# A change to a kernel

A Trainium2 kernel in raw Bass. Each change is traced through the code before it is run; then its result is given, and at the end why.

## The inputs

From the reference program:

~~~python
D_MODEL = 1024
BATCH = 1
SEQ = 1024
DEPTH = 1
DEC_BATCH = 8
DEC_SEQ = 1
PAST_LEN = 2048
PAGE_SIZE = 128
RW_HEADS = 8
RW_HEAD = 64
RW_WIDTH = RW_HEADS * RW_HEAD
DECAY_LORA = 64
AAA_LORA = 64
GATE_LORA = 128
RW_COLS = 3 * RW_WIDTH + DECAY_LORA + AAA_LORA + GATE_LORA
RW_GN_EPS = 1e-5 * RW_HEAD * RW_HEAD
DA_HEADS = 4
DA_QK = 64
DA_V = 2 * DA_QK
DA_QK_WIDTH = 2 * DA_HEADS * DA_QK
DA_V_WIDTH = DA_HEADS * DA_V
DA_COLS = 2 * DA_QK_WIDTH + DA_V_WIDTH
GATE_COLS = 2 * D_MODEL
IN_COLS = RW_COLS + DA_COLS + GATE_COLS
D_FF = 128 * ((8 * D_MODEL // 3 + 127) // 128)
ROPE_THETA = 10000.0
Q_BLOCK = 128
NORM_EPS = 1e-6
F32 = jnp.float32
kernel_name = "rwkv7_diffattn_macaron_hybrid_step"
~~~

The reference program's inputs, by name, type and shape:

~~~text
x_prompt: float32 [1, 1024, 1024]
x_sample: float32 [8, 1, 1024]
cache_k: float32 [1, 160, 128, 8, 64]
cache_v: float32 [1, 160, 128, 4, 128]
state_wkv: float32 [1, 8, 8, 64, 64]
state_shift: float32 [1, 8, 1792]
page_table: int32 [8, 16]
ffn1_norm: float32 [1, 1024]
ffn1_up: float32 [1, 1024, 5632]
ffn1_down: float32 [1, 2816, 1024]
mix_norm: float32 [1, 1024]
w_in: float32 [1, 1024, 5376]
gate_bias: float32 [1, 2048]
rw_mu: float32 [1, 1792]
rw_w0: float32 [1, 512]
rw_w2: float32 [1, 64, 512]
rw_a0: float32 [1, 512]
rw_a2: float32 [1, 64, 512]
rw_g2: float32 [1, 128, 512]
rw_k_k: float32 [1, 512]
rw_k_a: float32 [1, 512]
rw_r_k: float32 [1, 8, 64]
rw_ln_w: float32 [1, 512]
rw_ln_b: float32 [1, 512]
da_lq1: float32 [1, 64]
da_lk1: float32 [1, 64]
da_lq2: float32 [1, 64]
da_lk2: float32 [1, 64]
da_subln: float32 [1, 512]
w_proj_a: float32 [1, 512, 1024]
w_proj_b: float32 [1, 512, 1024]
w_out: float32 [1, 1024, 1024]
ffn2_norm: float32 [1, 1024]
ffn2_up: float32 [1, 1024, 5632]
ffn2_down: float32 [1, 2816, 1024]
final_norm: float32 [1024]
~~~

## The kernel

This version passes the check below. Parts that the changes do not touch are left out, as marked.

~~~python
import concourse.bass as bass
from concourse import mybir
from concourse.alu_op_type import AluOpType as ALU
from contextlib import ExitStack
import math
import numpy as np
F32 = mybir.dt.float32
F32R = mybir.dt.float32r
I32 = mybir.dt.int32
ACT = mybir.ActivationFunctionType
AX = mybir.AxisListType.X
ds = bass.ds
P = 128
D = 1024
KT = D // P
# ... lines 16 to 18 left out
NCH = 3
# ... lines 20 to 23 left out
RW_COLS = 3 * RW + 256
ZT = RW_COLS // P
HP = 4
QT0, VT0, GT0 = ZT, ZT + 2 * HP, ZT + 3 * HP
GT = 2 * KT
C = 128
NC = NP // C
# ... lines 31 to 39 left out
LEVELS = 5
# ... lines 41 to 59 left out
def shape_constants():
# ... lines 61 to 78 left out
    put("pair_st", ((s // 2 == t // 2) & (s < t)) * 1.0)
    for l in range(LEVELS):
        half = 2 << l
        put(f"level{l}", ((s // (2 * half) == t // (2 * half)) & (s // half % 2 == 0) & (t // half % 2 == 1)) * 1.0)
# ... lines 83 to 89 left out
UNITS = ZT + GT
# ... lines 91 to 93 left out
SIDE = sorted([(1, 3, "rows", 0, 0), (1, 4, "rows", 1, 0), (2, 1, "self", 0, 0), (15, 3, "z_rows", 0, 0)]
              + [(HALF_OF[4 * b], 6, "q", b, 0) for b in range(NS)]
              + [(u + part, 1 + 3 * j, ("w", "a", "kk", "back")[part], h, j)
                 for h, u in enumerate(PREP_AT) for part in range(4) for j in range(1 if part == 2 else 3)])
NSIDE = len(SIDE)
SIDE_AT = {}
for _i, _piece in enumerate(SIDE):
    SIDE_AT[_piece[2:]] = _i + 1
LINES = [
# ... lines 103 to 111 left out
    [("x_moved0", 9), ("kv_moved0", 8), ("probs_made", 64), ("ck_t1_moved", NC * LEVELS)],
    [("x_moved1", 9), ("kv_moved1", 8), ("w_moved", 32), ("y_root", 1)],
    [("x_high", 9), ("side_moved", NSIDE), ("o_moved", 32), ("ck_tok_moved", 24), ("ya_high", NCH)],
    [("x_squared", 9), ("lam_exp", 1), ("z_act", 2), ("s_exp", 2), ("osum_moved", NS), ("ck_r_moved", NC), ("yb_high", NCH)],
    [("rstd_moved", 3), ("kk_scaled", HP), ("o_sq", 1), ("ck_u_moved", 2 * NC), ("merge_high", KT)],
    [("kk_sq", HP), ("ck_y_out", NC), ("y_moved1", 4)], [("ck_lo_moved", NC), ("o_root", 1)],
    [("tok_clear", 1), ("par_moved", 2), ("lam_prod", 1), ("x_scaled", 9), ("rope_done", 8), ("z_place", ZT), ("neg_max", 64),
     ("ck_lt", NC), ("yb_full", NCH), ("merge_full", KT), ("y_moved0", 5)],
    [("x_low", 9), ("vsam_made", HP), ("z_last", ZT), ("w_ready", 32), ("ck_aka", NC), ("yb_split", NCH),
     ("merged", KT)],
    [("ksam_made", 1), ("s_self_prod", 1), ("s_max_part", 1), ("s_shifted", 2), ("s_sum_part", 1),
# ... lines 123 to 129 stand in the diff
     ("o_sums", 1), ("ck_dy", NC * LEVELS), ("wkv_trans", 1), ("y_parts", 4 * NCH), ("tok_summed", 1)],
    [("side_made", NSIDE), ("w_trans_lo", 32), ("ck_tok", 24)],
    [("w_trans_hi", 16), ("ck_t1", NC * LEVELS)],
    [("o_done", 32), ("ck_dx", NC * (LEVELS - 1)), ("merge_a", KT)],
    [("value_used", 32), ("ck_r", NC)], [("osum_trans", NS), ("ck_u", 16)],
    [("z_diff", ZT), ("ck_mask", NC * LEVELS)], [("b_made", HP), ("ck_at", NC)], [("kp_made", HP), ("ck_bt", NC)],
# ... lines 136 to 160 left out
    def at(self, name, n):
        return self[name], n + self.base.get(name, 0)
def build(nc, A):
    ctx = ExitStack()
    with ctx:
        ev = Events(nc, ctx)
# ... lines 167 to 169 left out
        def at(name, cols, offset=None, dt=F32):
            if offset is None:
                offset = place[0]
                place[0] = (place[0] + cols * 4 + 31) // 32 * 32
            return nc.alloc_sbuf_tensor_at(name, [P, cols], dt, offset=offset)
# ... lines 175 to 179 left out
        def tiles(name, first, n, dt=F32):
# ... lines 181 to 205 left out
        def K(name, n=None):
            width = n or dict(CONST_COLS)[name]
            first = CONST_AT[name]
            if first >= CONST_AT[LOOP_CONSTS]:
                first -= CONST_AT[LOOP_CONSTS]
                return masks[:, first:first + width]
            return const[:, first:first + width]
# ... lines 213 to 273 left out
        aka, akr, arb = [both_heads(C) for _ in range(3)]
        Xs, Ys, btm = [[both_heads(64) for _ in range(2)] for _ in range(3)]
        bts, kts = [[per_head(C) for _ in range(2)] for _ in range(2)]
        LT, LO, T1s, Rs, Us = [both_heads(64) for _ in range(5)]
        vtok, ktok, btok, Pinv = [per_head(C) for _ in range(4)]
# ... lines 279 to 306 left out
        PS = ctx.enter_context(nc.psum_tensor("ps", [P, 8, 512], F32))
# ... lines 308 to 311 left out
        def ps4(bank, first=0, n=64):
# ... lines 313 to 360 left out
        def over_heads(a):
            return a.unsqueeze(1).broadcast_to([a.shape[0], HP, a.shape[1]])
        def over_blocks(a):
            return a.unsqueeze(1).broadcast_to([a.shape[0], 2 * HP, a.shape[1]])
        def over_both(a):
            return a.unsqueeze(1).unsqueeze(1).broadcast_to([a.shape[0], 2, HP, a.shape[1]])
        def heads8(a):
            return a.rearrange("p x h n -> p (x h) n")
        halves = (slice(0, 64), slice(64, 128))
# ... lines 370 to 372 left out
        def settle(eng):
            if eng is nc.scalar:
                nc.scalar.activation(idle[:, 0:1], idle[:, 1:2], ACT.Copy)
            else:
                nc.gpsimd.tensor_tensor(idle[:, 2:3], idle[:, 1:2], idle[:, 1:2], ALU.add)
            eng.drain()
        STEPS = 8 * HP
        FILL_STEP = [s for s in range(HP, STEPS - 2) for _ in range(2 if s in (17, 19, 22, 25, 26, 28) else 1)]
        def level(c, l):
            return c * LEVELS + l + 1
        def by_head(bank):
# ... lines 384 to 391 stand in the diff
        DS_PS, Y_PS = ps4(3), ps4(4, 0, C)
        FIRST = 4 * HP
        def score_at(step, m):
            return m * 512 + step % 2 * 1024 if step < FIRST else m * 1024
        VIEW_SC = SC.rearrange("p (b g m) -> p b g m", b=NS, g=PAGES)
# ... lines 397 to 399 left out
        def _(sp):
# ... lines 401 to 437 left out
            for n in range(UNITS + 2):
                if n < UNITS:
                    m = Z_ORDER[n] if n < ZT else GT0 + n - ZT
# ... lines 441 to 494 left out
        def _(pool):
# ... lines 496 to 513 left out
            for h in range(HP):
                pool.wait_ge(*ev.at("rope_done", HP + h + 1))
                pool.dma_start(k_save[h], Kr[:, h, :]).then_inc(ev["k_saved"], 16)
                for half in range(2):
                    pool.wait_ge(*ev.at(f"kv_moved{half}", h + 1))
                    pool.dma_start(rows4("k_prompt", half, h), kst[half]).then_inc(ev[f"k_stored{half}"], 16)
            for half in range(2):
                pool.wait_ge(*ev.at(f"kv_moved{half}", 2 * HP))
                pool.dma_start(A["v_prompt"][0, 0, half * 512:half * 512 + 512].rearrange("(t p) h d -> p t (h d)", p=P),
                               Vtok[:, 4 * half:4 * half + 4, :]).then_inc(ev["v_stored"], 16)
# ... lines 524 to 526 left out
            def spill_z(n):
# ... lines 528 to 530 left out
                pool.wait_ge(*ev.at("z_mixed", n + 1))
# ... lines 532 to 535 left out
            for n in range(UNITS):
# ... lines 537 to 544 left out
                if n >= ZT:
                    pool.wait_ge(*ev.at(f"gate_made{s}", p - ZPAIRS + 1))
                    pool.dma_start(g_save[n - ZT], T[:, s, :]).then_inc(ev[f"gate_saved{s}"], 16)
                for h in range(HP):
                    if PREP_AT[h] + 4 == n:
                        pool.wait_ge(*ev.at("cum_made", 2 * h + 2))
                        pool.dma_start(cum_save[h], cum).then_inc(ev["prep_stored"], 16)
                        pool.wait_ge(*ev.at("kk_made", h + 1))
# ... lines 553 to 560 left out
                if n == 16:
                    pool.wait_ge(*ev.at("side_moved", SIDE_AT["z_rows", 0, 0]))
                    pool.dma_start(A["shift_prompt"][0].rearrange("b (m p) -> (b m) p", p=P), zrow[0:ZT, :])\
                        .then_inc(ev["z_rows_stored"], 16)
                    pool.dma_start(A["shift_sample"][0].rearrange("b (m p) -> (b m) p", p=P), zrow[ZT:9 * ZT, :])\
# ... lines 566 to 572 left out
            pool.wait_ge(*ev.at("z_stored0", 16 * ring_before(ZT)))
            pool.wait_ge(*ev.at("z_stored1", 16 * ring_before(ZT + 1)))
# ... lines 575 to 598 left out
            def mask(c, l):
                n = c * LEVELS + l
                if n >= 2:
                    pool.wait_ge(*ev.at("ck_t1", n - 1))
                nc.gpsimd.tensor_tensor(heads8(btm[n % 2]), heads8(LT), over_blocks(K(f"level{l}")), ALU.mult)\
                    .then_inc(ev["ck_mask"], 1)
            def first_masks(c):
                pool.wait_ge(*ev.at("ck_lt", c + 1))
                mask(c, 0)
# ... lines 608 to 615 stand in the diff
                pool.wait_ge(*ev.at(done, 16 * HP))
            pool.wait_ge(*ev.at("masks_loaded", 16))
            pool.wait_ge(*ev.at("w_trans_lo", STEPS - 1))
            pool.wait_ge(*ev.at("w_trans_hi", STEPS - 1 - 4 * HP))
            pool.wait_ge(*ev.at("value_used", 4 * NS))
# ... lines 621 to 644 left out
            pool.wait_ge(*ev.at("ya_split", NCH))
# ... lines 646 to 656 left out
            pool.wait_ge(*ev.at("yb_split", NCH))
# ... lines 658 to 666 left out
        def _(act):
            sc = nc.scalar
            def split(s, c):
                act.wait_ge(*ev.at(f"w_loaded{s}", (c + 1) * 32))
                act.wait_ge(*ev.at(f"unit_done{s}", c))
                sc.activation(whi[s], stg[s], ACT.Copy).then_inc(ev[f"w_high{s}"], 1)
# ... lines 673 to 676 left out
            for t in range(10):
                n = P if t < 8 else NS
                if t < 9:
                    for half in range(2):
                        act.wait_ge(*ev.at("x_trans", 2 * t + half + 1))
                        sc.activation(X[:, 4 * half:4 * half + 4, t * P:t * P + n],
                                      PS[:, 6 + half, 0:4 * n].rearrange("p (k n) -> p k n", k=4), ACT.Copy)\
                            .then_inc(ev[f"x_moved{half}"], 1)
                if t:
                    b = slice((t - 1) * P, (t - 1) * P + (P if t < 9 else NS))
                    act.wait_ge(*ev.at("x_scaled", t))
                    sc.activation(H[0][:, :, b], turned(t - 1), ACT.Copy).then_inc(ev["x_high"], 1)
# ... lines 689 to 700 left out
            for half in range(2):
                sc.activation(rstd[:, 512 * half:512 * half + 512], PS[:, 6 + half, :], ACT.Copy).then_inc(ev["rstd_moved"], 1)
            act.wait_ge(*ev.at("rstd_rows", 2))
            sc.activation(rstd[:, NP:NT], PS[:, 6, 0:NS], ACT.Copy).then_inc(ev["rstd_moved"], 1)
            def x_final(m, k, c):
                name, acc = NORMS[m]
                act.wait_ge(*ev.at(f"psum_free{k % 2}", c + 1))
                if m < 2:
                    sc.activation(H[0][:, k, :], X[:, k, :], ACT.Copy, scale=param(name, k)).then_inc(ev["h_high"], 1)
# ... lines 710 to 712 left out
                if m == 2:
                    sc.activation(X[:, k, :], X[:, k, :], ACT.Copy, scale=param(name, k)).then_inc(ev["y_scaled"], 1)
# ... lines 715 to 718 left out
            def ffn(first, pairs, m):
                for gi, (j0, n) in enumerate(GROUPS):
                    def up(i, head=False):
# ... lines 722 to 731 left out
                        sc.activation(flat(G[0][:, ds(i, 1), :]), T[:, 1, :], ACT.Copy).then_inc(ev["ff_high"], 1)
# ... lines 733 to 750 left out
            def move_rows(i):
                for half in range(2):
                    act.wait_ge(*ev.at("kv_trans", 2 * i + half + 1))
                    if i < HP:
                        if i:
                            act.wait_ge(*ev.at(f"k_stored{half}", 16 * i))
# ... lines 757 to 759 left out
                    sc.activation(dst, PS[:, 6 + half, :].rearrange("p (t n) -> p t n", t=4), ACT.Copy)\
                        .then_inc(ev[f"kv_moved{half}"], 1)
# ... lines 762 to 770 left out
            def side_move(i, k, kind, a, j):
                act.wait_ge(*ev.at("side_made", i + 1))
                src, third = PS[:, 6 + i % 2, :], slice(j * CH, (j + 1) * CH)
                if kind == "rows":
                    sc.activation(srows[0:NS, 512 * a:512 * a + 512], src[0:NS], ACT.Copy).then_inc(ev["side_moved"], 1)
                if kind == "q":
                    if a >= 2:
                        act.wait_ge(*ev.at("k_used1", 2 * (a - 1)))
                    sc.activation(qrow[a % 2], src, ACT.Copy).then_inc(ev["side_moved"], 1)
# ... lines 780 to 784 left out
                if kind == "z_rows":
                    act.wait_ge(*ev.at("z_stored0", 16 * ring_before(ZT)))
                    sc.activation(zrow[0:9 * ZT, :], src[0:9 * ZT, 0:P], ACT.Copy).then_inc(ev["side_moved"], 1)
# ... lines 788 to 798 left out
                if kind == "back":
                    now = slice(3 * j * P, 3 * j * P + 3 * P if j < 2 else NT)
                    sc.activation(fac[:, now], src[:, 0:now.stop - now.start], ACT.Copy).then_inc(ev["side_moved"], 1)
            def squares(h):
                if h:
                    act.wait_ge(*ev.at("prep_stored", 4 * 16 * h))
                act.wait_ge(*ev.at("z_mixed", 2 + h + 1))
                sc.activation(kkh, kf[:, h, :], ACT.Copy, scale=param("rw_k_k", h)).then_inc(ev["kk_scaled"], 1)
# ... lines 807 to 816 left out
            def factors(h):
                act.wait_ge(*ev.at("kk_made", h + 1))
# ... lines 819 to 823 left out
            for n in range(UNITS):
# ... lines 825 to 827 left out
                if n == 2:
                    act.wait_ge(*ev.at("z_mixed", 2))
# ... lines 830 to 847 left out
            sc.activation(wsam, wsam, ACT.Exp, scale=LOGDECAY).then_inc(ev["w_sample"], 1)
            sc.activation(span, span, ACT.Exp, scale=LOGDECAY).then_inc(ev["ck_span"], 1)
            def sample_exp():
                act.wait_ge(*ev.at("s_shifted", 2))
                sc.activation(SC, SC, ACT.Exp, scale=SCALE).then_inc(ev["s_exp"], 1)
                sc.activation(sexp, sself, ACT.Exp, scale=SCALE).then_inc(ev["s_exp"], 1)
            def probs(step):
# ... lines 855 to 859 left out
                for m in range(2):
                    act.wait_ge(*ev.at("neg_max", 2 * step + m + 1))
                    b = score_at(step, m)
                    sc.activation(pr[:, s, m, 0:n], PSf[:, b:b + n], ACT.Exp,
                                  bias=small[:, 16 + 4 * s + m:17 + 4 * s + m], scale=SCALE,
                                  accum_out=small[:, 18 + 4 * s + m:19 + 4 * s + m]).then_inc(ev["probs_made"], 1)
            def decays(c):
# ... lines 867 to 869 left out
                for h in range(HP):
                    last = sc.activation(Pb[:, h, :], CUMX[h][:, c, :], ACT.Exp, scale=LOGDECAY)
                last.then_inc(ev["ck_p"], 1)
                for h in range(HP):
                    last = sc.activation(Pinv[:, h, :], CUMX[h][:, c, 1:C + 1], ACT.Exp, scale=-LOGDECAY)
                last.then_inc(ev["ck_p"], 1)
            probs(0)
            for step in range(STEPS):
# ... lines 878 to 884 left out
                sc.activation(wT[s][:, 0:n], PSf[:, 4 * 512:4 * 512 + n], ACT.Copy).then_inc(ev["w_moved"], 1)
# ... lines 886 to 893 left out
                sc.activation(Q[:, step % HP, qi * P:(qi + 1) * P], PS[:, 6, 0:P], ACT.Copy)
                if step and step % HP == 0:
                    sc.activation(rmix[:, (qi - 1) * P:qi * P], PS[:, 6, P:2 * P], ACT.Copy, scale=1.0 / P).then_inc(ev["o_rows"], 1)
                if step == STEPS - 1:
                    sc.activation(rmix[0:96, qi * P:NP], PS[0:96, 6, P:2 * P], ACT.Copy, scale=1.0 / P)
# ... lines 899 to 901 left out
                for b in range(NS):
                    if FILL_STEP[4 * b + 3] == step:
                        act.wait_ge(*ev.at("value_used", 4 * b + 4))
                        sc.activation(osum, PS[:, 7, :], ACT.Copy).then_inc(ev["osum_moved"], 1)
            def move(c, k, dst):
                act.wait_ge(*ev.at("ck_tok", 3 * c + k + 1))
# ... lines 908 to 918 stand in the diff
            act.wait_ge(*ev.at("o_sums", 1))
            sc.activation(rmix[96:P, NP - P:NP], PS[96:P, 3, 0:P], ACT.Copy, scale=1.0 / P)
            sc.activation(rmix[:, NP:NT], PS[:, 3, P:P + NS], ACT.Copy, scale=1.0 / P).then_inc(ev["o_rows"], 1)
            for c in range(NC + 1):
                p = c - 1
                if c < NC:
                    t1_move(c, 0)
                if c:
                    act.wait_ge(*ev.at("ck_r", p + 1))
                    sc.activation(Rs, R_PS, ACT.Copy).then_inc(ev["ck_r_moved"], 1)
                    if c == NC:
                        act.wait_ge(*ev.at("y_sample_in", 1))
                        sc.activation(Bf[:, :, NP:NT], CUM[:, :, NP:NT], ACT.Square).then_inc(ev["y_sample_sq"], 1)
                    solution(p, 0)
# ... lines 933 to 939 stand in the diff
                    t1_move(c, 2)
                if c:
                    act.wait_ge(*ev.at("ck_y", p + 1))
                    sc.activation(CUM[:, :, p * C:(p + 1) * C], Y_PS, ACT.Copy)
                    sc.activation(Bf[:, :, p * C:(p + 1) * C], Y_PS, ACT.Square).then_inc(ev["ck_y_out"], 1)
                if c < NC:
                    t1_move(c, 3)
                    move(c, 0, vtok)
# ... lines 948 to 956 left out
            for j in range(NCH):
                b = third_of(j)
                act.wait_ge(*ev.at("y_used", 2 * NCH + j + 1))
                sc.activation(YA[0][:, :, b], CUM[:, :, b], ACT.Copy).then_inc(ev["ya_high"], 1)
            act.wait_ge(*ev.at("wkv_stored", 16))
            for j in range(NCH):
                b = third_of(j)
                act.wait_ge(*ev.at("yb_full", j + 1))
                sc.activation(YB[0][:, :, b], ybonus[:, :, b], ACT.Copy).then_inc(ev["yb_high"], 1)
            split(0, AT_MERGE)
            def merge(i, end):
                for s in range(2):
# ... lines 969 to 971 left out
                    sc.activation(flat(M[0][:, ds(i * 2 + s, 1), :]), T[:, 0, :], ACT.Copy).then_inc(ev["merge_high"], 1)
# ... lines 973 to 980 left out
            for t in range(1, 9, 2):
# ... lines 982 to 985 left out
                sc.activation(yout[t % 4], PSf[:, b:b + 1024], ACT.Copy, scale=tok[:, t:t + 1]).then_inc(ev["y_moved1"], 1)
        @block.vector
        def _(dve):
            ev.prime(dve, "vector")
            v = nc.vector
            def in_turn(instruction):
                dve.drain()
# ... lines 993 to 999 left out
            in_turn(v.tensor_copy(zshift, PS[:, 5, P:P + NS * ZT].rearrange("p (b m) -> p b m", m=ZT)).then_inc(ev["par_moved"], 1))
# ... lines 1001 to 1018 left out
            in_turn(v.tensor_scalar(tok, tok, 1.0 / D, EPS, ALU.mult, ALU.add).then_inc(ev["tok_mean"], 1))
# ... lines 1020 to 1022 left out
            def x_final(m, k):
# ... lines 1024 to 1029 left out
                if k:
                    in_turn(v.tensor_tensor(acc, acc, T[:, k % 2, :], ALU.add).then_inc(ev["sq_added"], 1))
            def norm_end(m):
                acc = NORMS[m][1]
                dve.wait_ge(*ev.at("sq_summed", m + 1))
                in_turn(v.tensor_scalar(ch3(acc), dense[1], 1.0 / D, EPS, ALU.mult, ALU.add).then_inc(ev["mean_made"], 1))
# ... lines 1036 to 1080 left out
            def rope(dst, u):
# ... lines 1082 to 1087 left out
                in_turn(v.tensor_tensor(dst, dst, T[:, s, :], ALU.add).then_inc(ev["rope_done"], 1))
# ... lines 1089 to 1154 left out
            def unit_keys(h):
                dve.wait_ge(*ev.at("side_moved", SIDE_AT["back", h, 2]))
                in_turn(v.tensor_tensor(kkh, kkh, fac, ALU.mult).then_inc(ev["kk_made"], 1))
            q_diag(0)
            split(1, AT_Z)
            for n in range(UNITS):
# ... lines 1161 to 1186 left out
                if n < ZT:
                    dve.wait_ge(*ev.at("z_diff", n + 1))
                    in_turn(v.scalar_tensor_tensor(zm, zm, param("rw_mu", m), z, ALU.mult, ALU.add).then_inc(ev["z_mixed"], 1))
# ... lines 1190 to 1233 left out
            def maxima(step):
# ... lines 1235 to 1237 left out
                for a, k in ((0, 2),) if qi < 4 else ((0, 1), (1, 1)):
# ... lines 1239 to 1242 left out
                    in_turn(v.tensor_tensor(diag, diag, K("causal").unsqueeze(1).broadcast_to([P, k, P]), ALU.add))
# ... lines 1244 to 1247 left out
            def o_inverse(qi):
                b = slice(qi * P, (qi + 1) * P if qi < 7 else NT)
                dve.wait_ge(*ev.at("o_rows", qi + 1))
                in_turn(v.tensor_scalar(rmix[:, b], rmix[:, b], 0.0, EPS, ALU.max, ALU.add))
# ... lines 1252 to 1281 left out
            def wide(name):
                return K(name).unsqueeze(1).broadcast_to([P, 2 * HP, C])
            def blocks(c):
                x = heads8(Xs[c % 2])
                dve.wait_ge(*ev.at("ck_blocks", c + 1))
                if c:
                    dve.wait_ge(*ev.at("ck_mask", level(c - 1, LEVELS - 1)))
                in_turn(v.tensor_tensor(LT, ABA_PS, over_both(K("strict_neg")), ALU.mult).then_inc(ev["ck_lt"], 1))
# ... lines 1290 to 1307 stand in the diff
                in_turn(v.tensor_tensor(new, Ss[p % 2], DS_PS, ALU.add))
                in_turn(v.tensor_tensor(new, new, bc(span[:, :, p:p + 1], 64), ALU.mult).then_inc(ev["ck_s"], 1))
                if p + 1 < NC:
                    mean = mean8[:, 0:HP]
                    in_turn(v.tensor_reduce(mean, new, AX, ALU.add))
                    in_turn(v.scalar_tensor_tensor(Sc[(p + 1) % 2], mean.unsqueeze(2).broadcast_to([P, HP, 64]), -1.0 / 64, new,
                                                   ALU.mult, ALU.add).then_inc(ev["ck_sc"], 1))
            def centred_values(c):
                dve.wait_ge(*ev.at("ck_tok_moved", 3 * c + 1))
                in_turn(v.tensor_reduce(mean8, vtok.rearrange("p h (x n) -> p (h x) n", x=2), AX, ALU.add))
                mean = mean8.rearrange("p (h x) -> p h x", h=HP).unsqueeze(3).broadcast_to([P, HP, 2, 64])
                in_turn(v.tensor_scalar(mean8, mean8, 1.0 / 64, None, ALU.mult))
                in_turn(v.tensor_tensor(Bf[:, :, c * C:(c + 1) * C].rearrange("p h (x n) -> p h x n", x=2),
                                        vtok.rearrange("p h (x n) -> p h x n", x=2), mean, ALU.subtract).then_inc(ev["ck_vc"], 1))
            def centred_solution(p):
                dve.wait_ge(*ev.at("ck_u_moved", 2 * p + 2))
                in_turn(v.tensor_reduce(mean8, heads8(Us), AX, ALU.add))
                mean = mean8.rearrange("p (x h) -> p x h", x=2).unsqueeze(3).broadcast_to([P, 2, HP, 64])
                in_turn(v.tensor_scalar(mean8, mean8, 1.0 / 64, None, ALU.mult))
                in_turn(v.tensor_tensor(KKn[:, :, p * C:(p + 1) * C].rearrange("p h (x n) -> p x h n", x=2), Us, mean, ALU.subtract)
                        .then_inc(ev["ck_uc"], 1))
            def token_rows(p):
# ... lines 1330 to 1332 left out
                in_turn(v.tensor_scalar(Rf[:, 0, cols], PS[:, 7, 0:n], 0.0, GN_EPS, ALU.max, ALU.add))
# ... lines 1334 to 1336 left out
            def state_step(k):
# ... lines 1338 to 1344 left out
                if part == 1:
                    in_turn(v.tensor_reduce(sa, stm, AX, ALU.add))
# ... lines 1347 to 1355 left out
                if part == 6:
                    in_turn(v.tensor_tensor(S, S, stm, ALU.add).then_inc(ev["state_new"], 1))
                if part == 7:
                    in_turn(v.tensor_tensor(stm, S, row, ALU.mult).then_inc(ev["row_used"], 1))
                if part == 8:
                    in_turn(v.tensor_reduce(ysam[:, h, :], stm, AX, ALU.add).then_inc(ev["y_sample"], 1))
# ... lines 1362 to 1368 left out
            for c in range(NC + 1):
                p = c - 1
                if c < NC:
                    level_sums(c, 0)
                    dve.wait_ge(*ev.at("ck_aka_made", c + 1))
                    in_turn(v.tensor_tensor(heads8(aka), heads8(AKA_PS), wide("strict"), ALU.mult).then_inc(ev["ck_aka"], 1))
                else:
                    dve.wait_ge(*ev.at("y_sample_sum", 1))
                    in_turn(v.scalar_tensor_tensor(CUM[:, :, NP:NT], PS[:, 5, 0:HP * NS].rearrange("p (h b) -> p h b", h=HP), -1.0 / 64,
                                                   ysam, ALU.mult, ALU.add).then_inc(ev["y_sample_in"], 1))
# ... lines 1379 to 1391 left out
                if c < NC:
# ... lines 1393 to 1396 left out
                    in_turn(v.tensor_tensor(heads8(akr), heads8(AKR_PS), wide("incl"), ALU.mult).then_inc(ev["ck_akr"], 1))
                    level_sums(c, 4)
                    dve.wait_ge(*ev.at("ck_abr_made", c + 1))
                    in_turn(v.tensor_tensor(heads8(arb), heads8(ABR_PS), wide("incl"), ALU.mult).then_inc(ev["ck_arb"], 1))
# ... lines 1401 to 1406 left out
            def ya_low(j):
                b = third_of(j)
                dve.wait_ge(*ev.at("ya_high", j + 1))
                in_turn(v.tensor_tensor(YA[1][:, :, b], CUM[:, :, b], YA[0][:, :, b].bitcast(F32), ALU.subtract)
                        .then_inc(ev["ya_split"], 1))
# ... lines 1412 to 1426 left out
            for j in range(NCH):
# ... lines 1428 to 1430 left out
                in_turn(v.scalar_tensor_tensor(CUM[:, HP - 1, b], CUM[:, HP - 1, b], param("rw_ln_b", HP - 1), gate[:, HP - 1],
                                               ALU.add, ALU.mult).then_inc(ev["y_used"], 1))
                if j:
                    ya_low(j - 1)
            for j in range(NCH):
                b, scale = third_of(j), spread_at(3 * NCH + j)
# ... lines 1437 to 1446 left out
            def merge(i, end):
                for s in range(2):
# ... lines 1449 to 1454 left out
                    in_turn(v.tensor_tensor(ch3(T[:, 0, :]), ch3(ga), dense[0], ALU.mult).then_inc(ev["merge_a_free"], 1))
# ... lines 1456 to 1458 left out
                    in_turn(v.tensor_tensor(T[:, 0, :], T[:, 0, :], T[:, 1, :], ALU.add).then_inc(ev["merge_full"], 1))
# ... lines 1460 to 1463 left out
            for k in range(KT):
# ... lines 1465 to 1469 left out
                in_turn(v.tensor_tensor(ch3(X[:, k, :]), ch3(X[:, k, :]), dense[s], ALU.add).then_inc(ev[f"psum_free{s}"], 1))
# ... lines 1471 to 1473 left out
            in_turn(v.tensor_scalar(tok[:, 0:8], PS[:, 6, 0:8], 1.0 / D, EPS, ALU.mult, ALU.add).then_inc(ev["tok_mean"], 1))
# ... lines 1475 to 1488 left out
        def _(pe):
# ... lines 1490 to 1513 left out
            def norm_sum(m):
                pe.wait_ge(*ev.at("sq_added", (m + 1) * (KT - 1)))
                pe.wait_ge(*ev.at("psum_free1", (AT_QK, AT_FFN2)[m]))
                column_sums(1, K("ones"), NORMS[m][1]).then_inc(ev["sq_summed"], 1)
# ... lines 1518 to 1525 left out
            def turn_x(t):
                n = P if t < 8 else NS
                pe.wait_ge(*ev.at(f"x_loaded{t}", 16))
                for half in range(2):
                    if t:
                        pe.wait_ge(*ev.at(f"x_moved{half}", t))
# ... lines 1532 to 1597 left out
            def turn_rows(i):
# ... lines 1599 to 1602 left out
                for half in range(2):
                    if i:
                        pe.wait_ge(*ev.at(f"kv_moved{half}", i))
# ... lines 1606 to 1610 left out
            for u in range(3 * HP):
# ... lines 1612 to 1615 left out
                if u == 2:
                    pe.wait_ge(*ev.at("lam_prod", 1))
                    mm(PS[:, 7, 0:1], K("top_ones"), small[:, 2:3], start=True, stop=True)
                    mm(PS[:, 7, 1:2], K("bottom_ones"), small[:, 2:3], start=True, stop=True).then_inc(ev["lam_sums"], 1)
# ... lines 1620 to 1624 left out
            def side_piece(i, k, kind, a, j):
# ... lines 1626 to 1641 left out
                if kind == "z_rows":
                    pe.wait_ge(*ev.at("z_last", ZT))
# ... lines 1644 to 1674 left out
            def sample_sums():
                pe.wait_ge(*ev.at("s_sum_part", 1))
                pe.wait_ge(*ev.at("k_used1", 4 * NS // 2))
                mm(PS[:, 7, 0:64], K("ones"), smaxp, start=True, stop=True).then_inc(ev["s_sum"], 1)
# ... lines 1679 to 1715 left out
            for step in range(8 * HP):
# ... lines 1717 to 1725 left out
                for t in range(qi + 1):
                    last = nc.tensor.transpose(PS[:, 4 + t // 4, (t % 4) * P:(t % 4 + 1) * P],
                                               pr[:, s, 0, t * P:(t + 1) * P], K("ident"))
# ... lines 1729 to 1751 left out
            def blocks(c):
                art, bt = ar[c % 2], bts[c % 2]
# ... lines 1754 to 1757 left out
                for h in range(HP):
                    for x, t in SQUARES:
                        q, s = halves[x], halves[t]
                        mm(ABA_PS[s, x, h], bt[q, h, s], art[q, h, 0, s], start=True, stop=True)
                for h in range(HP):
                    for x, t in SQUARES:
                        q, s = halves[x], halves[t]
                        last = mm(L_PS[s, x, h], art[q, h, 0, s], bt[q, h, s], start=True, stop=True)
                last.then_inc(ev["ck_blocks"], 1)
            def lower_products(c, l):
                m, x = btm[(c * LEVELS + l) % 2], Xs[c % 2]
                pe.wait_ge(*ev.at("ck_mask", level(c, l)))
                if l == 0:
# ... lines 1771 to 1780 stand in the diff
                pe.wait_ge(*ev.at("ck_t1_moved", level(c, l)))
                if l == 0:
                    pe.wait_ge(*ev.at("ck_y_first", c + 1))
# ... lines 1784 to 1793 stand in the diff
                        for q in halves:
                            last = mm(DY_PS[q, a, h], T1s[q, a, h], y[q, a, h], start=True, stop=True)
                last.then_inc(ev["ck_dy"], 1)
            def grams(out, left, right, done):
                for h in range(HP):
                    for x, q in enumerate(halves):
                        last = mm(out[:, x, h], left[q, h, :], right[q, h, :], start=True, stop=True)
                last.then_inc(ev[done], 1)
            def turn(c, k, src):
                for h in range(HP):
                    last = nc.tensor.transpose(TOK_PS[k][:, h], src[:, h], K("ident"))
                last.then_inc(ev["ck_tok"], 1)
            def right_side(p):
                art, old = ar[p % 2], Ss[p % 2]
                pe.wait_ge(*ev.at("ck_tok_moved", 3 * p + 3))
# ... lines 1809 to 1825 stand in the diff
                if c < NC:
                    pe.wait_ge(*ev.at("ck_lo_moved", c + 1))
                for x, q in enumerate(halves):
                    for h in range(HP):
                        mm(DS_PS[q, h], ktok[:, h, q], vtok[:, h, q], start=True, stop=False)
                        last = mm(DS_PS[q, h], btok[:, h, q], Us[:, x, h], start=False, stop=True)
                last.then_inc(ev["ck_ds"], 1)
            def outputs(p):
                art, old = ar[p % 2], Sc[p % 2]
# ... lines 1835 to 1838 left out
                for h in range(HP):
                    for x, q in enumerate(halves):
                        mm(Y_PS[q, h], old[q, h, :], art[q, h, 1, :], start=(h == 0), stop=False)
                pe.wait_ge(*ev.at("ck_vc", p + 1))
                for h in range(HP):
                    for x, q in enumerate(halves):
                        mm(Y_PS[q, h], vc[:, h, q], akr[:, x, h], start=False, stop=False)
                pe.wait_ge(*ev.at("ck_uc", p + 1))
                for h in range(HP):
                    for x, q in enumerate(halves):
# ... lines 1849 to 1866 left out
            for h in range(HP):
                last = mm(PS[32 * h:32 * h + 1, 3, P:P + NS], K("ones")[:, 0:1], osq_sample[:, h, :], start=True, stop=True)
            last.then_inc(ev["o_sums"], 1)
            for c in range(NC + 1):
                p, run_level = c - 1, c < NC
                art, bt, kt = ar[c % 2], bts[c % 2], kts[c % 2]
# ... lines 1873 to 1876 left out
                if c == NC:
                    pe.wait_ge(*ev.at("y_sample", HP))
                    pe.wait_ge(*ev.at("ck_arb", NC))
                    mm(PS[:, 5, 0:HP * NS], K("block_ones"), flat(ysam), start=True, stop=True).then_inc(ev["y_sample_sum"], 1)
                if run_level:
                    level_products(c, 0)
                if c:
# ... lines 1884 to 1890 stand in the diff
                        pe.wait_ge(*ev.at("ck_arb", c))
                    else:
                        pe.wait_ge(*ev.at("ck_lt", 1))
                    grams(AKA_PS, kt, art[:, :, 0, :], "ck_aka_made")
                    lower_products(c, 1)
# ... lines 1896 to 1916 stand in the diff
                    state_change(p)
                if run_level:
                    level_products(c, 2)
                if c:
                    outputs(p)
# ... lines 1922 to 1937 left out
                else:
                    pe.wait_ge(*ev.at("ck_lo_moved", 1))
                grams(AKR_PS, kt, art[:, :, 1, :], "ck_akr_made")
# ... lines 1941 to 1947 left out
                grams(ABR_PS, bt, art[:, :, 1, :], "ck_abr_made")
                pe.wait_ge(*ev.at("ck_akr", c + 1))
                turn(c, 2, bt)
            pe.wait_ge(*ev.at("ck_s", NC + 1))
            for h in range(HP):
                last = nc.tensor.transpose(ps4(6, 0, P)[0:64, h], Ss[NC % 2][:, h], K("ident"))
            last.then_inc(ev["wkv_trans"], 1)
            pe.wait_ge(*ev.at("ck_rows_in", NC))
            for part in range(4 * NCH):
                kind, j = divmod(part, NCH)
# ... lines 1958 to 1960 left out
                if 2 <= part < 3 * NCH + 2:
                    pe.wait_ge(*ev.at("y_used", part - 1))
                if part == NCH:
# ... lines 1964 to 1982 left out
            pe.wait_ge(*ev.at("ya_split", NCH))
            pe.wait_ge(*ev.at("yb_full", 2))
            def merge(i, head=False):
                for s in range(2):
                    m = i * 2 + s
                    pe.wait_ge(*ev.at(f"w_split{s}", i + (AT_MERGE + 1)))
                    if not (head and s == 0):
                        pe.wait_ge(*ev.at("merge_a_free", m))
                    product(0, YA, HP, 0, s).then_inc(ev["merge_a"], 1)
                    if head and s == 0:
                        pe.wait_ge(*ev.at("yb_split", NCH))
# ... lines 1994 to 1998 left out
            pe.wait_ge(*ev.at("merge_a_free", KT))
# ... lines 2000 to 2045 left out
~~~

## The check

Each version is built for the chip and then run in the instruction-level simulator with its race detector on. The run must end, and the outputs must be finite and agree with the reference within bounds. A version can fail by a data race, a semaphore race, a deadlock, NaN or inf, wrong values, a read of memory that it has not written, or a refusal by the build. The simulator fills memory that was never written with NaN and refuses most reads of bytes that still belong to an earlier tile. The race detector takes semaphore waits and drains, with what follows from them, as order. Queue order serves between TensorE's matmuls and transposes, except in the row-tile case below; on another engine it does not order a compute instruction's write after an earlier compute instruction's read, whatever the distance. It also counts as data races, when nothing orders them, two engines on one PSUM bank and 32-partition quadrant, reads included; two matmuls from different row tiles of one tiling mode into one bank and quadrant; and two Pool instructions in which different Q7 cores both read or both write the same 16 partitions, the cores being counted from each operand's start partition. A wait on an engine's compute instruction covers its earlier compute instructions. Most reads of SBUF or PSUM bytes last written under another tensor's name are refused, padding included.

## Change 1, to the kernel above

~~~diff
--- before.py
+++ after.py
@@ -123,7 +123,7 @@
      ("s_weights", 2), ("o_sample", NS), ("ck_x", NC), ("wkv_made", 1)],
     [("q_diag", NS), ("ck_akr", NC)],
     [("wsam_made", HP), ("ck_arb", NC)], [("run_made", HP), ("ck_x_level", NC * (LEVELS - 1))],
-    [("kk_made", HP), ("ck_y_level", NC * LEVELS), ("ya_split", NCH), ("merge_a_free", KT)], [("z_mixed", ZT), ("ck_r_full", NC)],
+    [("kk_made", HP), ("ck_y_level", NC * LEVELS), ("ya_split", NCH), ("merge_a_free", KT)], [("z_mixed", ZT), ("ck_r_full", 2 * NC)],
     [("norm_inverse", HP), ("ck_s", NC + 1)],
     [("x_trans", 18), ("kv_trans", 16), ("scores_done", 32), ("ck_blocks", NC), ("y_trans", 9)],
     [("par_trans", 1), ("rstd_rows", 2), ("lam_sums", 1), ("s_sum", 1),
@@ -384,8 +384,11 @@
             return PS[:, bank, :].rearrange("p (x h n) -> p x h n", x=2, h=HP)
         def two_banks(bank, first):
             return PS[:, bank:bank + 2, first:first + HP * 64].rearrange("p x (h n) -> p x h n", h=HP)
-        T1_PS, DX_PS, DY_PS, U_PS = [by_head(b) for b in (0, 1, 2, 7)]
-        R_PS, LO_PS, L_PS, ABA_PS = [two_banks(b, n) for b, n in ((3, 0), (3, 256), (5, 0), (5, 256))]
+        def across(t, x):
+            return halves[t ^ x]
+        DY_PS, U_PS = by_head(2), by_head(7)
+        T1_PS, DX_PS, R_PS, LO_PS, L_PS, ABA_PS = [
+            two_banks(b, n) for b, n in ((0, 0), (0, 256), (3, 0), (3, 256), (5, 0), (5, 256))]
         AKA_PS, AKR_PS, ABR_PS = [PS[:, b:b + 2, :].rearrange("p x (h n) -> p x h n", h=HP) for b in (5, 3, 5)]
         heads = const[:, CONST_AT["top_ones"]:CONST_AT["top_ones"] + 2 * P].rearrange("p (a n) -> p a n", a=2)[:, :, 0]
         TOK_PS = [ps4(7, 0, C), ps4(7, 0, C), ps4(3, 0, C)]
@@ -608,8 +611,12 @@
                 if c >= 2:
                     pool.wait_ge(*ev.at("ck_u", 2 * c - 2))
                 y = heads8(Ys[c % 2])
-                nc.gpsimd.tensor_tensor(y, heads8(LT), over_blocks(K("pair_st")), ALU.mult).then_inc(ev["ck_y_pair"], 1)
-                pool.wait_ge(*ev.at("ck_y_pair", c + 1))
+                pair = over_heads(K("pair_st"))
+                nc.gpsimd.tensor_tensor(Ys[c % 2][:, 0], LT[:, 0], pair, ALU.mult).then_inc(ev["ck_y_pair"], 1)
+                for t, q in enumerate(halves):
+                    pool.wait_ge(*ev.at("ck_y_pair", 3 * c + t + 1))
+                    nc.gpsimd.tensor_tensor(Ys[c % 2][across(t, 1), 1], LT[q, 1], pair[q], ALU.mult).then_inc(ev["ck_y_pair"], 1)
+                pool.wait_ge(*ev.at("ck_y_pair", 3 * c + 3))
                 nc.gpsimd.tensor_tensor(y, y, over_blocks(K("ident_stack")), ALU.add).then_inc(ev["ck_y_first"], 1)
                 mask(c, 1)
             for done in ("kk_back", "b_back", "kp_back", "r_back"):
@@ -908,11 +915,12 @@
                 sc.activation(dst, TOK_PS[k], ACT.Copy).then_inc(ev["ck_tok_moved"], 1)
             def t1_move(c, l):
                 act.wait_ge(*ev.at("ck_t1", level(c, l)))
-                sc.activation(heads8(T1s), heads8(T1_PS), ACT.Copy).then_inc(ev["ck_t1_moved"], 1)
+                sc.activation(T1s, T1_PS, ACT.Copy).then_inc(ev["ck_t1_moved"], 1)
             def solution(p, half):
                 act.wait_ge(*ev.at("ck_u", 2 * p + half + 1))
-                q = halves[half]
-                sc.activation(heads8(Us)[q], heads8(U_PS)[q], ACT.Copy, scale=-1.0).then_inc(ev["ck_u_moved"], 1)
+                for x in range(2):
+                    last = sc.activation(Us[halves[half], x], U_PS[across(half, x), x], ACT.Copy, scale=-1.0)
+                last.then_inc(ev["ck_u_moved"], 1)
             act.wait_ge(*ev.at("o_sample", NS))
             sc.activation(osq_sample, Q[:, :, NP:NT], ACT.Square).then_inc(ev["o_sq"], 1)
             decays(1)
@@ -933,7 +941,9 @@
                 if c < NC:
                     t1_move(c, 1)
                     act.wait_ge(*ev.at("ck_lo", c + 1))
-                    sc.activation(LO[halves[0]], LO_PS[halves[0]], ACT.Copy).then_inc(ev["ck_lo_moved"], 1)
+                    for x, q in enumerate(halves):
+                        last = sc.activation(LO[halves[0], x], LO_PS[q, x], ACT.Copy)
+                    last.then_inc(ev["ck_lo_moved"], 1)
                 if c:
                     solution(p, 1)
                 if c < NC:
@@ -1290,18 +1300,19 @@
                 in_turn(v.tensor_tensor(Xs[c % 2], L_PS, over_both(K("pair_ts_neg")), ALU.mult))
                 in_turn(v.tensor_tensor(x, x, over_blocks(K("ident_stack")), ALU.add).then_inc(ev["ck_x"], 1))
             def level_sums(c, l):
-                x, y = heads8(Xs[c % 2]), heads8(Ys[c % 2])
+                y = heads8(Ys[c % 2])
                 if l < LEVELS - 1:
                     dve.wait_ge(*ev.at("ck_dx", c * (LEVELS - 1) + l + 1))
-                    in_turn(v.tensor_tensor(x, x, heads8(DX_PS), ALU.add).then_inc(ev["ck_x_level"], 1))
+                    in_turn(v.tensor_tensor(Xs[c % 2], Xs[c % 2], DX_PS, ALU.add).then_inc(ev["ck_x_level"], 1))
                 dve.wait_ge(*ev.at("ck_dy", level(c, l)))
                 in_turn(v.tensor_tensor(y, y, heads8(DY_PS), ALU.add).then_inc(ev["ck_y_level"], 1))
                 if 1 <= level(c, l) - 1 <= 9 * HP:
                     state_step(level(c, l) - 2)
             def full_side(p):
-                q = halves[1]
                 dve.wait_ge(*ev.at("ck_lu", p + 1))
-                in_turn(v.tensor_tensor(Rs[q], Rs[q], R_PS[q], ALU.add).then_inc(ev["ck_r_full"], 1))
+                for x in range(2):
+                    q = across(1, x)
+                    in_turn(v.tensor_tensor(Rs[q, x], Rs[q, x], R_PS[q, x], ALU.add).then_inc(ev["ck_r_full"], 1))
             def next_state(p):
                 new = Ss[(p + 1) % 2]
                 dve.wait_ge(*ev.at("ck_ds", p + 1))
@@ -1771,10 +1782,10 @@
                     pe.wait_ge(*ev.at("ck_x", c + 1))
                 else:
                     pe.wait_ge(*ev.at("ck_x_level", c * (LEVELS - 1) + l))
-                for a in range(2):
-                    for h in range(HP):
-                        for q in halves:
-                            last = mm(T1_PS[q, a, h], m[q, a, h], x[q, a, h], start=True, stop=True)
+                for h in range(HP):
+                    for t, q in enumerate(halves):
+                        for a in range(2):
+                            last = mm(T1_PS[across(t, a), a, h], m[q, a, h], x[q, a, h], start=True, stop=True)
                 last.then_inc(ev["ck_t1"], 1)
             def level_products(c, l):
                 y = Ys[c % 2]
@@ -1784,10 +1795,11 @@
                 if level(c, l) > 1:
                     pe.wait_ge(*ev.at("ck_y_level", level(c, l) - 1))
                 if l < LEVELS - 1:
-                    for a in range(2):
-                        for h in range(HP):
-                            for q in halves:
-                                last = mm(DX_PS[q, a, h], y[q, a, h], T1s[q, a, h], start=True, stop=True)
+                    for h in range(HP):
+                        for t, q in enumerate(halves):
+                            for a in range(2):
+                                r = across(t, a)
+                                last = mm(DX_PS[q, a, h], y[r, a, h], T1s[r, a, h], start=True, stop=True)
                     last.then_inc(ev["ck_dx"], 1)
                 for a in range(2):
                     for h in range(HP):
@@ -1809,17 +1821,21 @@
                 pe.wait_ge(*ev.at("ck_aka", p + 1))
                 pe.wait_ge(*ev.at("ck_s", p + 1))
                 for h in range(HP):
-                    for x, q in enumerate(halves):
-                        mm(R_PS[:, x, h], art[q, h, 0, :], old[q, h, :], start=(h == 0), stop=False)
-                for x in range(2):
-                    for h in range(HP):
-                        last = mm(R_PS[:, x, h], aka[:, x, h], vtok[:, h, halves[x]], start=False, stop=(h == HP - 1))
+                    mm(R_PS[:, 0, h], art[halves[0], h, 0, :], old[halves[0], h, :], start=(h == 0), stop=False)
+                    for t, q in enumerate(halves):
+                        mm(R_PS[across(t, 1), 1, h], art[halves[1], h, 0, q], old[halves[1], h, :], start=(h == 0), stop=False)
+                for h in range(HP):
+                    mm(R_PS[:, 0, h], aka[:, 0, h], vtok[:, h, halves[0]], start=False, stop=(h == HP - 1))
+                for h in range(HP):
+                    for t, q in enumerate(halves):
+                        last = mm(R_PS[across(t, 1), 1, h], aka[:, 1, h, q], vtok[:, h, halves[1]], start=False, stop=(h == HP - 1))
                 last.then_inc(ev["ck_r"], 1)
-            def solve(p, q):
+            def solve(p, t):
                 y = Ys[p % 2]
-                for x in range(2):
-                    for h in range(HP):
-                        last = mm(U_PS[q, x, h], y[q, x, h], Rs[q, x, h], start=True, stop=True)
+                for h in range(HP):
+                    for x in range(2):
+                        r = across(t, x)
+                        last = mm(U_PS[r, x, h], y[r, x, h], Rs[r, x, h], start=True, stop=True)
                 last.then_inc(ev["ck_u"], 1)
             def state_change(p):
                 pe.wait_ge(*ev.at("ck_u_moved", 2 * p + 2))
@@ -1884,7 +1900,7 @@
                     pe.wait_ge(*ev.at("ck_r_moved", p + 1))
                     pe.wait_ge(*ev.at("ck_y_level", level(p, LEVELS - 1)))
                     pe.wait_ge(*ev.at("ck_akr", p + 1))
-                    solve(p, halves[0])
+                    solve(p, 0)
                 if run_level:
                     pe.wait_ge(*ev.at("ck_kt", c + 1))
                     if c:
@@ -1896,21 +1912,21 @@
                 if c:
                     pe.wait_ge(*ev.at("ck_u_moved", 2 * p + 1))
                     pe.wait_ge(*ev.at("ck_lo_moved", p + 1))
-                    for x in range(2):
-                        for h in range(HP):
-                            last = mm(R_PS[halves[1], x, h], LO[halves[0], x, h], Us[halves[0], x, h], start=True, stop=True)
+                    for h in range(HP):
+                        for x in range(2):
+                            last = mm(R_PS[across(1, x), x, h], LO[halves[0], x, h], Us[halves[0], x, h], start=True, stop=True)
                     last.then_inc(ev["ck_lu"], 1)
                 if run_level:
                     if c == 0:
                         pe.wait_ge(*ev.at("o_rows", 2 * HP))
                     for h in range(HP):
                         for x, q in enumerate(halves):
-                            last = mm(LO_PS[halves[0], x, h], bt[q, h, halves[0]], art[q, h, 0, halves[1]], start=True, stop=True)
+                            last = mm(LO_PS[q, x, h], bt[q, h, halves[0]], art[q, h, 0, halves[1]], start=True, stop=True)
                     last.then_inc(ev["ck_lo"], 1)
                     level_products(c, 1)
                 if c:
-                    pe.wait_ge(*ev.at("ck_r_full", p + 1))
-                    solve(p, halves[1])
+                    pe.wait_ge(*ev.at("ck_r_full", 2 * p + 2))
+                    solve(p, 1)
                 if run_level:
                     lower_products(c, 2)
                 if c:
~~~

### Trace

1. Hunks in order.
 - LINES: `ck_r_full` goes from NC to `2 * NC`; it is last on its line.
 - Views: `across(t, x)` is `halves[t ^ x]`. T1_PS moves from bank 0 to banks 0/1 columns 0-255; DX_PS moves from bank 1 to banks 0/1 columns 256-511. DY_PS (2), U_PS (7), R/LO (3/4) and L/ABA (5/6) stay.
 - Pool: the first Ys becomes three instructions, `ck_y_pair` rises 3 per chunk.
 - ACT: `t1_move` is 4-D; `solution` and the LO copy become two activations each.
 - DVE: `level_sums` reads DX_PS in 4-D; `full_side` becomes two instructions, each with an increment.
 - PE: `lower_products`, DX, `right_side`, `solve`, `ck_lu` and LO get new row/column placement; the last wait is `2 * p + 2`.

2. Is the layout consistent? For x=1, Ys holds time half t at `across(t, 1)`, so half 0 is at partitions 64-127. LT, btm and Xs stay natural.
 - T1: `mm(T1_PS[across(t, a), a, h], m[q, a, h], x[q, a, h])` gives swapped T1s for a=1.
 - DX: `y[r]` and `T1s[r]` with r=across(t,a) share partitions, and the output is at natural q, as Xs needs.
 - DY: `T1s[q]` and `y[q]` are both swapped, and the output lands at the same q, as Ys needs. `level_sums` adds it to y unchanged.
 - `ident_stack` is added to both halves alike; its name and its use over both halves fit a stacked identity.

3. Row tiles in banks 0 and 1.
 - T1, a=0: row 0 to partitions 0-63, row 64 to 64-127, bank 0. T1, a=1: row 0 to 64-127, row 64 to 0-63, bank 1.
 - DX, a=0: r=q, bank 0, same map. DX, a=1: t=0 has r=64-127 and output 0-63; t=1 has r=0-63 and output 64-127, bank 1.
 - Each bank and quadrant sees one row tile from T1 and DX alike. DY in bank 2 keeps row q to q. All are `start=True, stop=True`, so written bits cannot mix sums.

4. T1 and DX now share banks; can PE, ACT and DVE meet there?
 - Level l: PE writes T1, ACT waits `ck_t1` and reads, PE waits `ck_t1_moved` and writes DX, DVE waits `ck_dx`, reads, and increments `ck_x_level`.
 - PE's next T1 waits `ck_x_level` c*4+l. With c=0, l=1: value 1, after the first DX read. With c=3, l=4: value 16, after that chunk's last DX read.
 - At l=4 no DX is made. T1(c+1,0) comes after PE's wait on `ck_t1_moved` level(c,4). ACT's next read waits a T1 that already waited for DVE. Every pair is ordered.
 - Before the loop, banks 0-3 held scores. ACT read them in `probs(31)`, whose results PE transposes afterwards, and `neg_max` precedes `probs`. Bank 1 is free as bank 0 was.

5. Pool for chunk c: instruction 1 writes `Ys[:, 0]` on 128 partitions. Then a wait for 3c+1, then reads 0-63 and writes 64-127; a wait for 3c+2, then reads 64-127 and writes 0-63; a wait for 3c+3, then the identity add.
 - Different Q7 cores do touch the same partitions: core 0 reads LT at 64 in the third, where core 4 read in `mask(c, 0)`. The wait on instruction 1 covers that mask, and each later pair has its own wait. The Trainium skill's GPSIMD page says consecutive Pool instructions are no barrier and asks for a wait where one reads partitions that a different core wrote in the preceding one.
 - Slot reuse: `ck_u` 2c-2 is the second solve of chunk c-2, for c=2 value 2. Closed.
 - Both halves and both x are written before the add reads y.

6. Semaphore totals. `ck_r_full`: p=0 gives 1, 2 and the wait is 2; p=NC-1 gives 2*NC. Nothing follows it on its line.
 - `ck_y_pair` ends at 3*NC. Its declaration is not among the printed lines, so whether a later name shares its semaphore cannot be read. The printed waits 3c+t+1 and 3c+3 fit the increments.

7. `right_side`, banks 3/4.
 - x=0: row tile 0, M=128, bank 3. x=1: row tile 64, M=64, one matmul per t into bank 4 at `across(t, 1)`.
 - `start=(h == 0)` occurs once per t. The Trainium skill's PSUM page gives the zero region as the bank times the written quadrants, so each t clears its own half, and h=1..3 overwrite with bits clear. The aka products (K=128) then add with the same columns q.
 - Does row 64 into bank 4 partitions 0-63 meet Y_PS (bank 4, row 0 to 0-63, same mode)? `right_side(p)` waits `ck_tok_moved` 3p+3, and ACT took `ck_y` before that move. Ordered.

8. `ck_lu`: row 0 into bank 3 partitions 64-127 and bank 4 partitions 0-63. The latter last had row 64 from R; between stand `ck_r`, ACT's copy and PE's wait on `ck_r_moved`. Closed.
 - LO follows at once: row 0 to bank 3 partitions 0-63, row 64 to bank 4 partitions 64-127. These quadrants are disjoint from `ck_lu`.
 - DVE's `full_side` reads bank 3 64-127 and bank 4 0-63 while PE writes LO and ACT reads `LO_PS[q, x]` in the complementary quadrants. No collision.
 - Values: LO.T @ Us[half 0] yields half-1 rows, placed where Rs keeps half 1. ACT's write of LO for chunk c waits `ck_lo`, after PE's earlier `ck_lu` read.

9. `solve` and `solution`, bank 7. solve(p,0) writes x=0 at 0-63 and x=1 at 64-127; solve(p,1) writes the complement. Row r goes to column r throughout.
 - Both solves now touch all quadrants, so can solve(p,1) overlap ACT's `solution(p, 0)`? solve(p,1) waits `ck_r_full`, which follows `ck_lu`, which PE issued after `ck_u_moved` 2p+1. Ordered.
 - `Us[halves[half], x]` from `U_PS[across(half, x), x]` restores natural time, as `state_change` and `centred_solution` need. In and out start at 0 or 64, on whole quadrants.
 - TOK_PS use of bank 7: `ck_tok_moved` 3p+3 stands before, `ck_u_moved` 2p+2 in `state_change` after. `token_rows` reads `PS[:, 7, 0:n]` on all quadrants, and its call sites are left out; the earlier first solve already wrote two of those quadrants.
 - Rs: solve(p,0) reads the halves that `full_side` does not write.

10. `state_change` writes bank 3 after `ck_lo_moved` c+1 and `ck_u_moved` 2p+2, the latter behind `ck_r_full`. Only the last of each activation pair increments; a wait on it covers its neighbour. Operands are [64,4,64] or [128,2,4,64], with one PSUM input per DVE instruction.

11. Forecast: no fault on printed lines. The riskiest new access is DX sharing banks 0/1 with T1, closed by `ck_x_level` before the next T1. The remaining doubt is the unseen `ck_y_pair` declaration. A pass is expected.

Verdict before the run: it passes the check (chance of passing: 80 in 100).

### Result

The version passed the check. It also gave the right result on a Trainium2 chip.

## Why change 1 passed

A near version failed with a data race:

~~~text
PsumBankConflict: PSUM bank conflict (core 0): PE WRITE(ps) and the earlier PE WRITE(ps) both use PSUM bank 4, partitions 0-31, and nothing orders them: the earlier instruction is PE instruction #9104 and engine PE is only synchronized with PE instructions through #9072. PSUM collision: two Tensor Engine matmuls from different row tiles (stationary operands at SBUF partitions 0 and 64, tiling mode 64x64) write the same PSUM bank quadrant (partitions 0-63 and 0-63) without ordering. The PE array runs different row tiles of one tiling mode concurrently; on trn2 this is NRT error 1004 (PSUM_COLLISION) at 4 or more fp32 columns per matmul and silently wrong sums at 1-2 columns.
[cut]
~~~

From that version to this one:

~~~diff
--- before.py
+++ after.py
@@ -942,5 +942,7 @@
                     t1_move(c, 1)
                     act.wait_ge(*ev.at("ck_lo", c + 1))
-                    sc.activation(LO[halves[0]], LO_PS[halves[0]], ACT.Copy).then_inc(ev["ck_lo_moved"], 1)
+                    for x, q in enumerate(halves):
+                        last = sc.activation(LO[halves[0], x], LO_PS[q, x], ACT.Copy)
+                    last.then_inc(ev["ck_lo_moved"], 1)
                 if c:
                     solution(p, 1)
@@ -1920,5 +1922,5 @@
                     for h in range(HP):
                         for x, q in enumerate(halves):
-                            last = mm(LO_PS[halves[0], x, h], bt[q, h, halves[0]], art[q, h, 0, halves[1]], start=True, stop=True)
+                            last = mm(LO_PS[q, x, h], bt[q, h, halves[0]], art[q, h, 0, halves[1]], start=True, stop=True)
                     last.then_inc(ev["ck_lo"], 1)
                     level_products(c, 1)
~~~

The tightest place is bank 4 (`PS[:, 4]`), the x=1 half of R_PS and LO_PS. After the change, `ck_lu` writes `R_PS[across(1, x), x, h]` with `LO[halves[0], x, h]` as stationary operand: row tile 0, and for x=1 partitions 0-63 of bank 4. The LO products follow on the same queue, with no wait between them: the one printed there runs only when c is 0, and then no `ck_lu` is issued. Their x=1 stationary operand `bt[q, h, halves[0]]` starts at partition 64.

In this version the output is `LO_PS[q, x, h]`, so x=1 goes to partitions 64-127 of bank 4, and the two row tiles use disjoint quadrants. The near version wrote `LO_PS[halves[0], x, h]`: row tile 64 into partitions 0-63 of bank 4, just after row tile 0 wrote there. Its message names bank 4, stationary operands at partitions 0 and 64, both writing partitions 0-63. The source pair is likely `ck_lu` against LO, since the message gives only instruction numbers.

The rule stands in the check, the message and the PSUM page alike: different row tiles of one tiling mode may not write one bank and quadrant unordered. The two-part ACT copy then brings `LO_PS[q, x]` back to `LO[halves[0], x]`, where `ck_lu` reads it.

The trace in hindsight. Step 8 decided it: "These quadrants are disjoint from `ck_lu`", which is exactly what the near version lacked.



Step 6 left the `ck_y_pair` declaration open; the pass settles that in the simulator. Step 9 rested on the left-out call sites of `token_rows`, and step 4 on left-out lines of the score loop.

To carry over. When matmul outputs are moved to other partitions, list for each PSUM bank and quadrant the start partition of the stationary operand and the tiling mode of every writer, and check that writers from different row tiles of one tiling mode have a wait or an explicit drain between them or disjoint quadrants.
